# Conditioned transformer block with RWKV mixing, spatial gating and gated FFN

A Trainium2 kernel in Tile, and a series of changes to it. Each change is traced through the code, then its result is given.

The kernel runs one block over 1024 tokens of width 1024: an input projection, RWKV mixing in chunks of 64 beside a spatially gated MLP, a gated output projection, two layer norms and a gated feed-forward network. Large products split each fp32 operand into a high and a low `F32R` part and issue three matmuls per step into PSUM banks from `psA` and `psR`; the feed-forward products also combine blocks of operands so that fewer products are needed. Python generators interleave the tracing of independent work, for example `modrest`, which forms the modulation columns and stores gated `w_out` chunks to `wg_dram`, or `late`, which mixes the projection of one group with the tail of the group before it. Tiles come from pools with a fixed number of slots per tag, such as the five `w` slots of `wp`, and intermediates pass through DRAM tiles such as `y_dram`, `gt_dram`, `wg_dram` and `q_dram`. The framework derives the waits for data from the order in which reads and writes are traced, so a read gets no such wait for a write traced after it.

## The inputs

The reference program's inputs, by name, type and shape:

~~~text
x: float32 [1, 1024, 1024]
c: float32 [1, 1024]
emb_ln_g: float32 [1024]
emb_ln_b: float32 [1024]
w_ada: float32 [1, 1024, 6144]
b_ada: float32 [1, 6144]
w_in: float32 [1, 1024, 2848]
mu_shift: float32 [1, 1824]
sg_ln_g: float32 [1, 512]
sg_ln_b: float32 [1, 512]
w_s: float32 [1, 4, 128, 128]
b_s: float32 [1, 4, 128]
w0: float32 [1, 512]
w_up: float32 [1, 64, 512]
a0: float32 [1, 512]
a_up: float32 [1, 64, 512]
g_up: float32 [1, 160, 512]
k_k: float32 [1, 512]
k_a: float32 [1, 512]
r_k: float32 [1, 8, 64]
lnx_g: float32 [1, 512]
lnx_b: float32 [1, 512]
w_out: float32 [1, 1024, 1024]
ln1_g: float32 [1, 1024]
ln1_b: float32 [1, 1024]
w_ffn_in: float32 [1, 1024, 5632]
w_ffn_out: float32 [1, 2816, 1024]
ln2_g: float32 [1, 1024]
ln2_b: float32 [1, 1024]
~~~

## The kernel

This version passes the check below. Parts that the changes do not touch are left out, as marked.

~~~python
import math
from contextlib import ExitStack
import concourse.bass as bass
import concourse.tile as tile
from concourse import mybir
from concourse.masks import make_identity
from concourse._compat import with_exitstack
F32 = mybir.dt.float32
F32R = mybir.dt.float32r
F16 = mybir.dt.float16
AF = mybir.ActivationFunctionType
ALU = mybir.AluOpType
PSUM = bass.MemoryType.PSUM
DRAM = bass.MemoryType.DRAM
P = 128
S = 1024
D = 1024
NK = D // P
MIX = 512
FFN = 2816
NF = FFN // P
NH = NF // 2
ALPHA = 2.0 ** 0.25
LN_EPS = 1e-5
GN_EPS = 64e-5
KAPPA = math.exp(-0.5)
C = 64
TS = 1024.0
LAG = 24
FILL = 1
FILL2 = 3.6
FILLP = 3.25
LAGL = 24
FILL3 = 3.6
PJ0 = 11
NZ = 7
MIXN = 3
FILLM = 6
WABUF = 4
XBUF = 14
NA = 1
NBB = 2
HRI = 1
WLV = (0,)
NM = 3
NSML = 3
HLG = 9
NCOL = 3
RLATE = 10
MODC = 0.5
GDEL = 7
# ... lines 52 to 55 left out
EB = 0
H2V = (0, 1, 2, 3, 7)
A1G = (0, 2)
OM = ()
OS = ()
OY = 4
OA = 2
KO = (0, 1, 2, 4, 5, 6, 3, 7)
MB = (3, 3, 3, 3)
MP = 8
SD0 = 8
W4, W5 = 7, 5
GELU_A = math.sqrt(2.0 / math.pi)
GELU_B = math.sqrt(0.044715)
@with_exitstack
def kernel_body(ctx, tc, inp, out, dbg=None):
    nc = tc.nc
    dbg = dbg or {}
    V, A, G, T = nc.vector, nc.scalar, nc.gpsimd, nc.tensor
    def dump(name, ap, fn=None):
        if name in dbg:
            d = dbg[name]
            nc.sync.dma_start(fn(d) if fn else d, ap)
    def f(ap):
        return ap.bitcast(F32)
    const = ctx.enter_context(tc.tile_pool(name="const", bufs=1))
    dram = ctx.enter_context(tc.tile_pool(name="dram", bufs=1, space=DRAM))
    wp = ctx.enter_context(tc.tile_pool(name="wp", bufs=5))
    psA = ctx.enter_context(tc.tile_pool(name="psA", bufs=3, space=PSUM))
    psR = ctx.enter_context(tc.tile_pool(name="psR", bufs=5, space=PSUM))
    def pmm(name):
        return psA.tile([P, 512], F32, tag="mm", name=name)
    def pst(name):
        return psR.tile([P, 512], F32, tag="rk", name=name)
    actx = ExitStack()
    ca = actx.enter_context(tc.tile_pool(name="ca", bufs=1))
    y_dram = dram.tile([D, S], F32, name="y_dram")
    x1_dram = dram.tile([S, D], F32, name="x1_dram")
    g_dram = dram.tile([MIX, S], F32, name="g_dram")
    v_dram = dram.tile([S, MIX], F32, name="v_dram")
    w_dram = dram.tile([P, 4, 2, P], F32, name="w_dram")
    gt_dram = dram.tile([16, P], F32, name="gt_dram")
    wg_dram = [[[dram.tile([P, 2, 512], F32, name=f"wg{x}{n}{i}") for i in range(4)] for n in range(2)] for x in range(2)]
    def cst(shape, name, pool=None, dt=F32):
        return (pool or const).tile(shape, dt, tag=name, name=name)
    ident = cst([P, P], "ident")
    make_identity(nc, ident)
    ones1 = cst([P, 1], "ones1")
    G.memset(ones1, 1.0)
# ... lines 105 to 108 left out
    with tc.using_default_side("right"):
        cst([P, 88], "gapr", ctx.enter_context(tc.tile_pool(name="gr", bufs=1)))
        hp = hctx.enter_context(tc.tile_pool(name="hp", bufs=1))
        agp = hctx.enter_context(tc.tile_pool(name="agp", bufs=1))
    hh = hp.tile([P, NK, S], F32R, tag="hh", name="hh")
    hl = hp.tile([P, NK, S], F32R, tag="hl", name="hl")
    ag, ab = (agp.tile([P, D], F32, tag=n, name=n) for n in ("ag", "ab"))
    ra = actx.enter_context(tc.tile_pool(name="ra", bufs=1))
# ... lines 117 to 120 left out
    lora = ra.tile([P, S], F32, tag="lora", name="lora")
    wup = ra.tile([P, MIX], F32, tag="wup", name="wup")
    rkv = actx.enter_context(tc.tile_pool(name="rkv", bufs=NZ))
    sctx = ExitStack()
    st = sctx.enter_context(tc.tile_pool(name="st", bufs=1))
    xs = []
    for t in range(8):
        x = st.tile([P, D], F32, tag="x", name=f"x{t}", bufs=XBUF)
# ... lines 129 to 165 left out
    def cl(n, i=0, w=1):
        return cols[:, row[n] + i:row[n] + i + w]
# ... lines 168 to 173 left out
    def ln_stats(pool, src, n, eps, rstd, nmean, tag, pin=lambda i: i):
        st = pool.tile([P, n // 512, 6], F32, tag=tag + "st", name=tag + "st")
        for i in range(n // 512):
            pin(V.bn_stats(out=st[:, i, :], in_=src[:, i * 512:(i + 1) * 512]))
        mv = pool.tile([P, 2], F32, tag=tag + "mv", name=tag + "mv")
        pin(V.bn_aggr(out=mv, in_=st))
        ve = pool.tile([P, 1], F32, tag=tag + "ve", name=tag + "ve")
# ... lines 181 to 183 left out
    def wload(src, n):
        wr = wp.tile([P, NK, n], F32, tag="w", name="wr")
        nc.sync.dma_start(wr, src.rearrange("(k p) n -> p k n", p=P))
        return wr
    def wsplit(wr, eng=V, alloc=None):
        shape = [int(s) for s in wr.shape]
        alloc = alloc or (lambda name: wp.tile(shape, F32R, tag="w", name=name))
# ... lines 191 to 208 left out
    def drain(gen):
        while True:
            try:
                next(gen)
            except StopIteration as e:
                return e.value
    w_in = inp["w_in"][0]
    w_ada = inp["w_ada"][0]
    def ada(b, pool):
        acc = pool.tile([P, 1024], F32, tag="acc", name="acc", bufs=2)
        for k in range(NK):
            wa = pool.tile([P, 1024], F32, tag="wa", name="wa", bufs=WABUF)
# ... lines 221 to 240 left out
    with sctx:
        pc = pst("pc")
        T.transpose(pc[:, 0:8], stc, ident[0:8, 0:8])
        ct = st.tile([P, 8], F32, tag="ct", name="ct")
# ... lines 245 to 248 left out
        def hrs(hf):
# ... lines 250 to 252 left out
            hr[hf] = [st.tile([P, 2, 512], F32, tag="x", name=f"hr{hf}{k}", bufs=XBUF) for k in range(4)]
# ... lines 254 to 263 left out
        inx = lambda name: st.tile([P, NK, P], F32R, tag="x", name=name, bufs=XBUF)
# ... lines 265 to 283 left out
        wr = wp.tile([P, NK, 96], F32, tag="w", name="wr")
# ... lines 285 to 334 left out
        with masks:
# ... lines 336 to 348 left out
            LV = (1, 2, 4, 8, 16, 32)
# ... lines 350 to 387 left out
        def sx(shape, name, dt=F32):
            return st.tile(shape, dt, tag="x", name=name, bufs=XBUF)
# ... lines 390 to 395 left out
        def shift(pp, z0, z1, m, mi):
            mu, om = cl("mu", mi), omu[:, mi:mi + 1]
            bd = ra.tile([P, 1], F32, tag="bd", name="bd", bufs=2)
# ... lines 399 to 422 left out
        for q in range(4):
            for hf in range(2):
# ... lines 425 to 430 left out
                go = st.tile([P, 512], F32, tag="go", name="go", bufs=2)
                A.activation(go, pg, AF.Copy)
                nc.scalar.dma_start(g_dram[qs, ts], go)
        wsr = st.tile([P, 4, P], F32, tag="wsr", name="wsr")
# ... lines 435 to 437 left out
        wsT = st.tile([P, 4, P], F32, tag="wsT", name="wsT")
        cgd = st.tile([P, 4, P], F32, tag="cgd", name="cgd")
# ... lines 440 to 443 left out
        one2 = st.tile([P, P], F32, tag="one2", name="one2")
# ... lines 445 to 447 left out
        bsr = st.tile([P, 4, P], F32, tag="bsr", name="bsr")
# ... lines 449 to 457 left out
    rw = mctx.enter_context(tc.tile_pool(name="rw", bufs=1))
    T1, T2 = (rw.tile([P, 4, 2, P], F16, tag=n, name=n) for n in ("T1", "T2"))
    for tt in (T1, T2):
        G.memset(tt, 0.0)
    def rt(n, tag, name=None, shape=None, bufs=None, dt=F32):
        return rw.tile(shape or [P, n], dt, tag=tag, name=name or tag, bufs=bufs)
    def proj(q, res):
        for i, nm in enumerate("rkv"):
            c0 = 1024 + i * 512 + q * P
            pp = yield from mm_ws(wsplit(wload(w_in[:, c0:c0 + P], P)), hh, hl, P, pmm)
            z0 = rkv.tile([P, 512], F32, tag="z", name=f"{nm}{q}a")
            z1 = rkv.tile([P, 512], F32, tag="z", name=f"{nm}{q}b")
            shift(pp, z0, z1, P, i * 4 + q)
            res.append((z0, z1))
            yield 0
    def bc(ap, n, w):
        return ap.unsqueeze(1).to_broadcast([P, n, w])
    def rwkv(q, hf, zr, zk, zv, carry):
        def rs(shape, tag, name=None, dt=F32, bufs=2):
            return rw.tile(shape, dt, tag=tag, name=name or tag, bufs=bufs)
# ... lines 478 to 504 left out
        A.activation(Pi, cg, AF.Exp, scale=0.5 * KAPPA)
        pC = rt(8, "pC", bufs=2)
        V.tensor_copy(pC, Pp[:, :, C])
        for _ in range(E0):
            yield
        ps = pst("pn")
        for t in range(4):
            T.matmul(ps[:, 2 * t:2 * t + 2], sq[:, t * P:(t + 1) * P], bo2, start=True, stop=True)
        n8 = rt(8, "n8")
        V.tensor_scalar(out=n8, in0=ps[:, 0:8], scalar1=1e-24, scalar2=None, op0=ALU.max)
        G.tensor_tensor(out=n8, in0=n8, in1=nhalf[:, 0:8], op=ALU.pow)
        nb = rt(0, "t3", "nb", shape=[P, 4, P])
        A.activation(nb.rearrange("p t (h j) -> p (t h) j", h=2), n8.unsqueeze(2).to_broadcast([P, 8, C]), AF.Copy)
        for _ in range(E1):
            yield
        ps = pst("pnb")
        for t in range(4):
            T.transpose(ps[:, t * P:(t + 1) * P], nb[:, t, :], ident)
        kn = rt(512, "t2", "kn")
        V.scalar_tensor_tensor(out=kn, in0=k, scalar=cl("k_k", q), in1=ps, op0=ALU.mult, op1=ALU.mult)
        yield
        if not (q or hf):
            cst([P, 96], "gapw", rw)
        AR = rs([P, 2, 8, C], "AR")
# ... lines 529 to 531 left out
        BK = rt(0, "BK", shape=[P, 4, 4, C])
        Bv, Kv = BK[:, :, 0:4:3, :], BK[:, :, 1:3, :]
        V.tensor_tensor(out=kn, in0=kn, in1=Pi, op=ALU.mult)
        V.tensor_tensor(out=Bv, in0=c42(kn), in1=c42(a3), op=ALU.mult)
        yield
        V.tensor_tensor(out=Kv, in0=c42(kf), in1=c42(Pi), op=ALU.mult)
        rk = rt(512, "t2", "rk")
        V.scalar_tensor_tensor(out=rk, in0=r, scalar=cl("r_k", q), in1=kf, op0=ALU.mult, op1=ALU.mult)
        yield
        def bonus():
            ps = pst("pb")
            T.matmul(ps, bo, rk, start=True, stop=True)
            V.tensor_tensor(out=bn, in0=ps, in1=v, op=ALU.mult)
# ... lines 545 to 548 left out
        AW = rt(0, "AW", shape=[P, 4, 2, P])
        SB = rs([P, 4, 2, 2, 3 * C], "SB")
        UV = rs([P, 4, 2, 2, C], "UV")
        half = [(slice(0, 64), slice(64, 128)), (slice(64, 128), slice(0, 64))]
        ps = pst("ptA")
        for t in range(4):
            T.transpose(ps[:, t * P:(t + 1) * P], AR[:, 0, 2 * t:2 * t + 2, :].rearrange("p c t -> p (c t)"), ident)
        A.activation(AW[:, :, :, 0:C], ps.rearrange("p (t h j) -> p t h j", t=4, h=2), AF.Copy)
        yield
# ... lines 558 to 592 left out
        def each(fn):
            for t in range(4):
                for h in range(2):
                    for p in range(2):
                        fn(slice(p * 64, p * 64 + 64), t, h)
        def v8(ap):
            return ap.rearrange("p t h j -> p (t h) j")
        def ps4(ps):
            return ps.rearrange("p (t h j) -> p t h j", t=4, h=2)
        def v16(name):
            return rt(0, "zy", name, [P, 4, 2, C], 4, F16)
        def q16(name):
            return rt(0, "q16", name, [P, 4, 2, C], 2, F16)
        def mm8(ps, l, r, start=True, stop=True):
            o = ps4(ps)
            each(lambda pp, t, h: T.matmul(o[pp, t, h, :], l[pp, t, h, :], r[pp, t, h, :],
                                                     start=start, stop=stop))
            return ps.rearrange("p (x j) -> p x j", j=C)
# ... lines 611 to 615 left out
        def diag(fn):
            for t in range(4):
                for h in range(2):
                    fn(t, h)
# ... lines 620 to 623 left out
        Y = v16("Y")
        V.tensor_tensor(out=v8(Y), in0=ps.rearrange("p (x j) -> p x j", j=C), in1=bc(lm[1], 8, C), op=ALU.mult)
        G.tensor_tensor(out=v8(Y), in0=v8(Y), in1=bc(i16, 8, C), op=ALU.add)
        Z = v16("Z")
        for e, (pp, _) in enumerate(half):
            G.tensor_tensor(out=Z[pp], in0=T1[pp, :, :, e * C:e * C + C],
                            in1=lmT[pp].unsqueeze(1).unsqueeze(1).to_broadcast([C, 4, 2, C]), op=ALU.mult)
        G.tensor_tensor(out=v8(Z), in0=v8(Z), in1=bc(i16, 8, C), op=ALU.add)
        for m in LV[1:]:
            yield
            ps = pst("q")
            o = ps4(ps)
            diag(lambda t, h: T.matmul(o[:, t, h, :], T1[:, t, h, :], Y[:, t, h, :], start=True, stop=True))
            o = ps.rearrange("p (x j) -> p x j", j=C)
            Q = q16("Q")
            V.tensor_tensor(out=v8(Q), in0=o, in1=bc(lm[m], 8, C), op=ALU.mult)
            yield
            o = mm8(pst("y"), Z, Q)
            Yn = v16("Y")
            V.tensor_tensor(out=v8(Yn), in0=o, in1=v8(Y), op=ALU.add)
            if m == LV[-1]:
                Ym = q16("Ym")
                V.tensor_tensor(out=v8(Ym), in0=v8(Yn), in1=bc(i16, 8, C), op=ALU.subtract)
            o = mm8(pst("z"), Q, Z)
            Zn = v16("Z")
            V.tensor_tensor(out=v8(Zn), in0=o, in1=v8(Z), op=ALU.add)
            Y, Z = Yn, Zn
        yield
        ps = pst("e")
        o = ps4(ps)
        def estep(t, h):
            T.matmul(o[:, t, h, :], T1[:, t, h, :], Y[:, t, h, :], start=True, stop=False)
            T.matmul(o[:, t, h, :], T2[:, t, h, :], Y[:, t, h, :], start=False, stop=True)
        diag(estep)
        E = q16("E")
        V.scalar_tensor_tensor(out=v8(E), in0=v8(Ym), scalar=-TS, in1=ps.rearrange("p (x j) -> p x j", j=C),
                               op0=ALU.mult, op1=ALU.add)
        yield
        ps = pst("w")
        mm8(ps, E, Z)
        W = q16("W")
# ... lines 665 to 668 left out
        def zstep(pp, t, h):
            T.matmul(o2[pp, t, h, :], E[pp, t, h, :], Z[pp, t, h, :], start=True, stop=False)
            T.matmul(o2[pp, t, h, :], E[pp, t, h, :], W[pp, t, h, :], start=False, stop=True)
        each(zstep)
        Z16 = Z
        Z = rt(0, "Zf", "Zf", [P, 4, 2, C])
# ... lines 675 to 685 left out
        AU = rt(0, "AU", shape=[P, 4, 2, C])
# ... lines 687 to 698 left out
        def c64(ps):
            return ps.rearrange("p (c j) -> p c j", j=C)
        G1 = rt(0, "G1", "G1", [P, 4, 2, C])
        RH = rt(0, "RH", "RH", [P, 4, 2, C])
# ... lines 703 to 713 left out
        def hstep(ps, lhs, rhs):
            o = c64(ps)
            for c in range(8):
                for h in range(2):
                    T.matmul(o[h * 64:h * 64 + 64, c, :], lhs(c // 2, c % 2, h), rhs(c // 2, c % 2, h), start=True, stop=True)
# ... lines 719 to 730 left out
        ST = rt(0, "ST", shape=[P, 9, C])
# ... lines 732 to 784 left out
    def projg(c0):
        res = []
        pp = yield from mm_ws(wsplit(wload(w_in[:, c0:c0 + P], P)), hh, hl, P, pmm)
        for ps in pp:
            z = gm.tile([P, 512], F32, tag="gz", name="gz", bufs=2)
# ... lines 790 to 792 left out
    def late(c0, tail, side=iter(())):
        run = None
        for g in range(4):
            gen, i, zz = projg(c0 + g * P), 0, None
            while True:
                try:
                    w = next(gen)
                except StopIteration as e:
                    zz = e.value
                    break
                yield w
                i += 1
                if g == 3 and i >= SD0 and i % 2 == 0:
                    w = next(side, None)
                    if w:
                        yield w
                if run and i >= GDEL and next(run, None) is not None:
                    yield 1
            if run:
                yield from run
            run = tail(g, zz)
        yield from run
    def gmlp_v():
        def tail(g, zz):
            for tp in range(2):
# ... lines 818 to 820 left out
                vs = gm.tile([P, 4, P], F32, tag="gs", name="vs", bufs=2)
# ... lines 822 to 832 left out
    def gmlp_u():
        def tail(g, zz):
            ws = gm.tile([P, 2, P], F32, tag="ws", name="ws")
            nc.sync.dma_start(ws, w_dram[:, g, :, :])
            for tp in range(2):
                vt = gm.tile([P, 4, P], F32, tag="gs", name="vt", bufs=2)
                nc.sync.dma_start(vt, v_dram[tp * 512:tp * 512 + 512, g * P:(g + 1) * P].rearrange("(t p) d -> p t d", p=P))
                for t in range(4):
                    i = 4 * tp + t
# ... lines 842 to 847 left out
                V.scalar_tensor_tensor(out=so, in0=ps.rearrange("p (t w) -> p t w", t=4), scalar=hsg[:, g:g + 1],
                                       in1=bc(ws[:, 1, :], 4, P), op0=ALU.mult, op1=ALU.add)
                so2 = so.rearrange("p t w -> p (t w)")
                G.tensor_tensor(out=so2, in0=so2, in1=zz[tp], op=ALU.mult)
                nc.sync.dma_start(y_dram[g * P:(g + 1) * P, tp * 512:tp * 512 + 512], so2)
                if g == 3 and tp:
                    skipfirst()
                yield 3
        yield from late(0, tail, out_a())
    def gate(i, j):
        pg = pst("pg")
        T.transpose(pg[0:8, 0:P], modc[:, j:j + 8], ident)
        gr = wp.tile([8, P], F32, tag="w", name="gr")
        V.tensor_copy(gr, pg[0:8, 0:P])
        G.dma_start(gt_dram[i * 8:i * 8 + 8, :], gr)
    def gated_w(n, i):
        gh = gm.tile([P, 512], F32, tag="acc", name="gh")
        nc.gpsimd.dma_start(gh, gt_dram[4 * n:4 * n + 4, :].rearrange("r w -> (r w)").unsqueeze(0).to_broadcast([P, 512]))
        wg = wp.tile([P, 2, 512], F32, tag="w", name="wg")
        nc.sync.dma_start(wg, inp["w_out"][0, 2 * i * P:(2 * i + 2) * P, n * 512:n * 512 + 512]
                          .rearrange("(k p) n -> p k n", p=P))
        yield MODC
        while stores:
            stores.pop()()
        for k in range(2):
            G.tensor_tensor(out=wg[:, k, :], in0=wg[:, k, :], in1=gh, op=ALU.mult)
        yield MODC
        hi = wp.tile([P, 2, 512], F32R, tag="w", name="wgh")
        A.activation(hi, wg, AF.Copy)
        V.tensor_tensor(out=wg.bitcast(F32R), in0=wg, in1=f(hi), op=ALU.subtract)
        stores.append(lambda: (nc.sync.dma_start(wg_dram[0][n][i], f(hi)), nc.sync.dma_start(wg_dram[1][n][i], wg)))
    stores = []
    chunks = [(n, i) for n in range(2) for i in range(4)]
    def modrest():
        for j in range(16, 48, 4):
            acc = gm.tile([P, 512], F32, tag="acc", name="acc")
            for k in range(0, NK, 2):
                wa = wp.tile([P, 2, 512], F32, tag="w", name="wa2")
                nc.sync.dma_start(wa, w_ada[k * P:(k + 2) * P, j * P:(j + 4) * P].rearrange("(k p) n -> p k n", p=P))
                for i in range(2):
                    if k + i == 0:
                        V.tensor_scalar(out=acc, in0=wa[:, 0, :], scalar1=csl[:, 0:1], scalar2=None, op0=ALU.mult)
                    else:
                        V.scalar_tensor_tensor(out=acc, in0=wa[:, i, :], scalar=csl[:, k + i:k + i + 1], in1=acc,
                                               op0=ALU.mult, op1=ALU.add)
                yield MODC
                while stores:
                    stores.pop()()
            pm = pst("pm")
            for i in range(4):
                T.matmul(pm[:, i:i + 1], acc[:, i * P:(i + 1) * P], ones1, start=True, stop=True)
            V.tensor_tensor(out=modc[:, j:j + 4], in0=pm[:, 0:4], in1=bada[:, j:j + 4], op=ALU.add)
            if j == 20:
                gate(0, 16)
            for _ in range(0 if j < 24 or j > 40 else 1 if j in (24, 40) else 2):
                yield from gated_w(*chunks.pop(0))
        V.scalar_tensor_tensor(out=s2c, in0=modc[:, 32:40], scalar=1.0, in1=cl("g1", 0, 8), op0=ALU.add, op1=ALU.mult)
        V.scalar_tensor_tensor(out=b2c, in0=modc[:, 32:40], scalar=1.0, in1=cl("b1", 0, 8), op0=ALU.add, op1=ALU.mult)
        V.tensor_tensor(out=b2c, in0=b2c, in1=modc[:, 24:32], op=ALU.add)
        while stores:
            stores.pop()()
        gate(1, 40)
    def outk(t, k):
        i = KO.index(k)
        o, c = i % 4 * 2, i // 4 * 512
        return t[:, o:o + 2, c:c + 512]
    def out_w(k):
        for t, d in zip((hh, hl), wg_dram):
            for n in range(2):
                nc.sync.dma_start(f(outk(t, k))[:, n, :], d[n][k // 2][:, k % 2, :])
    def out_a():
        for k in KO[0:4]:
            out_w(k)
            yield OA
        m0.append(mixout(0))
        next(m0[0])
    def out_b():
        for i, k in enumerate(KO[4:]):
            out_w(k)
            yield OY
            for _ in range(MB[i]):
                yield next(m0[0])
    def mixout(t, wide=None):
        tsl = slice(t * P, (t + 1) * P)
# ... lines 932 to 935 left out
        elif t > 3:
            yh, yl = (bl[0].tile([P, NK, P], F32R, tag=n, name=n) for n in ("yh", "yl"))
            ya, yr = (bl[0].tile([P, 4, P], F32, tag="yr", name="yr") for _ in range(2))
        else:
            ya, yr = (rkv.tile([P, 4, P], F32, tag="z", name="yr") for _ in range(2))
            yh, yl = ([rkv.tile([P, 4, P], F32R, tag="z", name=n) for _ in range(2)] for n in ("yh", "yl"))
        def rows(y, k0, k1):
            return y[:, k0:k1, :] if t > 3 else y[k0 // 4][:, k0 % 4:(k1 - 1) % 4 + 1, :]
        def part(k0, k1, yr):
            nc.sync.dma_start(yr, src[:, k0:k1, :])
            A.activation(rows(yh, k0, k1), yr, AF.Copy)
            V.tensor_tensor(out=rows(yl, k0, k1), in0=yr, in1=f(rows(yh, k0, k1)), op=ALU.subtract)
# ... lines 948 to 955 left out
        for n, i in [(n, i) for kr in ((0, 4), (4, 6), (6, 7), (7, 8)) for n in range(2) for i in range(*kr)]:
# ... lines 957 to 963 left out
            ps = pss[n]
            T.matmul(ps, rows(yh, k, k + 1)[:, 0, :], outk(hh, k)[:, n, :], start=(i == 0), stop=False)
            T.matmul(ps, rows(yh, k, k + 1)[:, 0, :], outk(hl, k)[:, n, :], start=False, stop=False)
            T.matmul(ps, rows(yl, k, k + 1)[:, 0, :], outk(hh, k)[:, n, :], start=False, stop=(k == NK - 1))
            yield 3
        return pss
    bl, m0 = [], []
# ... lines 971 to 973 left out
    def rowload(dst, n):
        nc.sync.dma_start(dst, inp[n].unsqueeze(0).to_broadcast([P, D]))
    def skip(t, x, second):
        nc.sync.dma_start(x, inp["x"][0, t * P:(t + 1) * P, :])
        tc.keep_in_program_order(A.activation(x, x, AF.Identity, bias=nma[:, t:t + 1], scale=rsa[:, t:t + 1]))
        for n, e in ((0, G), (1, second)):
            ns = slice(n * 512, n * 512 + 512)
            tc.keep_in_program_order(e.tensor_tensor(out=x[:, ns], in0=x[:, ns], in1=ag[:, ns], op=ALU.mult))
            e.tensor_tensor(out=x[:, ns], in0=x[:, ns], in1=ab[:, ns], op=ALU.add)
    def norm1(pool, t, x, sk, mo, pin=lambda i: i, mid=()):
# ... lines 984 to 986 left out
        rr = pool.tile([P, 2], F32, tag="rr1", name="rr1")
# ... lines 988 to 997 left out
    def skipfirst():
        sb = rw.tile([P, 3, D], F32, tag="SB", name="rows", bufs=2)
        sk.extend([sb[:, 0, :], sb[:, 1, :], sb[:, 2, :]])
        skip(0, sk[0], G)
    def mixfirst():
        sk.append(rw.tile([P, D], F32, tag="AR", name="xAR", bufs=2))
        nxt = m0[0]
        for t in range(4):
            r = wp.tile([P, D], F32, tag="w", name="mr")
            if t == 3:
                x4.append(wp.tile([P, D], F32, tag="w", name="x4"))
# ... lines 1009 to 1022 left out
        with tc.using_default_side("right"):
            bl.append(wctx.enter_context(tc.tile_pool(name="bl", bufs=1)))
# ... lines 1025 to 1037 left out
    def chain(*g):
        for x in g:
            yield from x
# ... lines 1041 to 1044 left out
        def __init__(self, *gens):
            self.gens = list(gens)
            self.got = 0
# ... lines 1048 to 1054 left out
        def rest(self):
            while self.gens:
                drain(self.gens.pop(0))
            self.got = 0
# ... lines 1059 to 1066 left out
    gm = gmx.enter_context(tc.tile_pool(name="gm", bufs=1))
    vst = gm.tile([P, 8, 4, 6], F32, tag="vst", name="vst")
    vmv = gm.tile([P, 8, 2], F32, tag="vmv", name="vmv")
    vrs, vnm = (gm.tile([P, 8], F32, tag=n, name=n) for n in ("vrs", "vnm"))
# ... lines 1071 to 1108 left out
    early_fo = fctx.enter_context(tc.tile_pool(name="pre", bufs=1)).tile([P, 2, 512], F32, tag="fo", name="fo")
    ap = fi.enter_context(tc.tile_pool(name="ap", bufs=1))
    w4 = fi.enter_context(tc.tile_pool(name="w4", bufs=W4))
    w5 = fi.enter_context(tc.tile_pool(name="w5", bufs=W5))
    sp = fi.enter_context(tc.tile_pool(name="sp", bufs=4))
    a1h, a1l = (ap.tile([P, NK, 512], F32R, tag=n, name=n) for n in ("a1h", "a1l"))
    q_dram = [[dram.tile([min(2, NH - k), P, 1024], F32, name=f"q{j}_{k}")
               for k in range(0, NH, 2)] for j in range(7)]
    pinned = []
    def pin(ins):
        return tc.keep_in_program_order(ins) if pinned else ins
    def pair4(name):
        return w4.tile([P, 2, 512], F32R, tag="w4", name=name)
    keep = tc.keep_in_program_order
    def w5t(name):
        return w5.tile([P, 2, 512], F32R, tag="w5", name=name)
    def comb(src, name, t=None):
        t = pair4(name) if t is None else t
        v = [t[:, i, :].rearrange("p (k n) -> p k n", n=P) for i in range(2)]
        pin(A.activation(v[0], src, AF.Copy))
        pin(V.tensor_tensor(out=v[1], in0=src, in1=f(v[0]), op=ALU.subtract))
        return t
    def tmp(name):
        return ft.tile([P, 512], F32, tag="tmp", name=name, bufs=8)
    def tsub(o, a, b):
        return pin(V.tensor_tensor(out=o, in0=a, in1=b, op=ALU.subtract))
    def tsum(a, b, e):
        t = sp.tile([P, 4, P], F32, tag="ts", name="ts")
        pin(e.tensor_tensor(out=t, in0=a, in1=b, op=ALU.subtract))
        return t
    def part(j, o, src):
        sl = slice(j * P, (j + 1) * P)
        pin(A.activation(a2h[:, o:o + 4, sl], src, AF.Copy))
        yield
        pin(V.tensor_tensor(out=a2l[:, o:o + 4, sl], in0=src, in1=f(a2h)[:, o:o + 4, sl], op=ALU.subtract))
    def parts(o, src):
        for j in range(4):
            drain(part(j, o, src(j)))
# ... lines 1147 to 1151 left out
    class Col:
# ... lines 1153 to 1161 left out
        def load(self, o):
            return wload(w_fi[:, o + self.m * P:o + (self.m + 1) * P], P)
        def comb(self, src):
            return comb(src, "wc", self.pool.tile([P, 2, 512], F32R, tag="w5", name="wc") if self.pool else None)
# ... lines 1166 to 1172 left out
        def first(self, alloc=pmm, w=None):
            self.p1 = self.prod(alloc("p1"), w or comb(self.g0, "wc"), a1h, a1l, O1)
        def copy(self):
            pin(A.activation(self.b, self.p1, AF.Copy))
        def second(self, w=None):
            self.prod(self.p1, w or comb(self.g1, "wc"), a1h, a1l, O2, True)
        def silu(self):
            self.sg = tmp("sg")
            pin(A.activation(self.sg, self.p1, AF.Silu))
# ... lines 1182 to 1186 left out
        def sums2(self, e=None):
            self.t3 = tsum(self.u1, self.u0, e)
            self.t4 = tsum(self.g1, self.t2, e)
# ... lines 1190 to 1260 left out
        def value(self):
            self.f1 = tmp("u4")
            pin(A.activation(self.f1, self.b, AF.Copy))
            pin(V.tensor_tensor(out=self.f1, in0=self.e, in1=self.f1, op=ALU.add))
        def gate(self):
            pin(V.tensor_tensor(out=self.sg, in0=self.b, in1=self.sg, op=ALU.mult))
            self.f0 = self.sg
# ... lines 1268 to 1273 left out
    with ExitStack() as bctx:
        bp = bctx.enter_context(tc.tile_pool(name="bp", bufs=2))
        xs = x4 + [bp.tile([P, D], F32, tag="x", name="xb", bufs=3) for t in range(3)]
        ys = [[p.tile([P, NK, P], dt, tag=n, name="yw") for dt in (F32R, F32R, F32)]
# ... lines 1278 to 1282 left out
        s2 = [sp.tile([P, 4, P], F32, tag="s2", name="s2") for j in range(4)]
        def sums_a(j):
            r, r0 = raw[j + 4], raw[j]
            tsub(r0[:, 0:4, :], r0[:, 0:4, :], r[:, 0:4, :])
            tsub(s2[j], r[:, 4:8, :], r0[:, 0:4, :])
        def sums_b(j):
            r, r0 = raw[j + 4], raw[j]
            pin(V.tensor_tensor(out=r[:, 0:4, :], in0=r[:, 0:4, :], in1=r[:, 4:8, :], op=ALU.add))
            tsub(r0[:, 4:8, :], r0[:, 4:8, :], s2[j])
        def feat(t, x):
            p, n = (w4, "w4") if t < 5 else (w5, "w5")
            r = p.tile([P, NK, P], F32, tag=n, name="h2r")
            raw.append(r)
            for kh in range(2):
                pt = pst("pt2")
                for k in range(4):
                    T.transpose(pt[:, k * P:(k + 1) * P], x[:, (4 * kh + k) * P:(4 * kh + k + 1) * P], ident)
                for k in range(4):
                    kk = 4 * kh + k
                    if kh and t in H2V:
                        pin(V.tensor_scalar(out=r[:, kk, :], in0=pt[:, k * P:(k + 1) * P], scalar1=s2c[:, kk:kk + 1],
                                            scalar2=b2c[:, kk:kk + 1], op0=ALU.mult, op1=ALU.add))
                    else:
                        pin(A.activation(r[:, kk, :], pt[:, k * P:(k + 1) * P], AF.Identity, bias=b2c[:, kk:kk + 1],
                                         scale=s2c[:, kk:kk + 1]))
            if t < 4:
                tsl = slice(t * P, (t + 1) * P)
                A.activation(a1h[:, :, tsl], r, AF.Copy)
                def low():
                    tc.keep_in_program_order((G if t in A1G else V).tensor_tensor(
                        out=a1l[:, :, tsl], in0=r, in1=f(a1h)[:, :, tsl], op=ALU.subtract))
                lows.append(low)
                return
            if t < 6:
                sums_a(t - 4)
                sums_b(t - 4)
        def steps(g, n):
            for _ in range(n):
                next(g)
        nxt, feats, lows = m4[0], 0, []
        for t in range(4):
# ... lines 1324 to 1335 left out
            if t == 3:
# ... lines 1337 to 1342 left out
                w2 = []
                mid = [lambda: w2.append(comb(cs[0].g1, "wc", w5t("wc"))),
                       lambda: w2.append(comb(cs[0].t2, "wc", w5t("wc")))]
            norm1(bp, t + 4, xs[t], xs[t], pss, keep if t in (0, 3) else lambda i: i, mid if t == 3 else ())
            for fn in lows:
                fn()
# ... lines 1349 to 1351 left out
        with tc.using_default_side("right"):
            aq = fi.enter_context(tc.tile_pool(name="aq", bufs=1))
        a2h, a2l = (aq.tile([P, 20, 512], F32R, tag=n, name=n) for n in ("a2h", "a2l"))
        banks += [pst(f"b{i}") for i in range(2)]
        for c in cs:
            c.b = banks[c.m // NH]
        def begin(c, w):
            c.first(w=w)
            T.matmul(c.b, a1h[:, 0, 0:P], a1h[:, 0, :], start=True, stop=True)
        begin(cs[0], w1[0])
        sums_a(2)
        g = [part(j, 16, s2[j]) for j in range(4)]
        next(g[0])
        begin(cs[1], w1[1])
        cs[0].copy()
        feat(7, xs[3])
        next(g[1])
        sums_a(3)
# ... lines 1370 to 1372 left out
        w21 = comb(cs[1].g1, "wc")
        drain(g[2])
        cs[1].copy()
        cs[0].second(w2[0])
        cs[0].w6 = w2[1]
        next(g[3])
        drain(g[3])
        cs[1].second(w21)
# ... lines 1381 to 1383 left out
    ft = fi.enter_context(tc.tile_pool(name="ft", bufs=1))
# ... lines 1385 to 1387 left out
    def split2(pool, tag, src, name, t=None):
        if t is None:
            t = pool.tile([P, 2, 512], F32R, tag=tag, name=name)
        pin(A.activation(t[:, 0, :], src, AF.Copy))
        pin(V.tensor_tensor(out=t[:, 1, :], in0=src, in1=f(t[:, 0, :]), op=ALU.subtract))
        return t
    sub = lambda o, a, b: pin(V.tensor_tensor(out=o, in0=a, in1=b, op=ALU.subtract))
    cs += [None] * (len(order) - 4)
    tails = []
    def hook():
        if tails and next(tails[0], True):
            tails.pop(0)
    class Put:
        def __init__(self, j, kk, t):
            self.j, self.kk, self.t = j, kk, t
            self.q = w5.tile([P, 2, 512], F32R, tag="w5", name="qp")
            pin(A.activation(self.q[:, 0, :], t, AF.Copy))
        def end(self):
            q = self.q
            pin(V.tensor_tensor(out=q[:, 1, :], in0=self.t, in1=f(q[:, 0, :]), op=ALU.subtract))
            nc.sync.dma_start(q_dram[self.j][self.kk // 2][self.kk % 2], f(q).rearrange("p i n -> p (i n)"))
# ... lines 1409 to 1429 left out
    for i, m in enumerate(order):
        c = cs[i]
        def make(i=i):
            if 4 <= i + 2 < len(order):
                cs[i + 2] = Col(order[i + 2], True)
# ... lines 1435 to 1440 left out
        if i == len(order) - 4:
            nc.sync.dma_start(early_fo, w_fo[0:2 * P, 0:512].rearrange("(k p) n -> p k n", p=P))
        if i % 2 == 0:
            lo = c
            tails.append(lower(m % NH, lo))
        else:
            tails.append(upper(m % NH, lo, c))
    c.finish()
    while tails:
        hook()
    pinned.clear()
    def qload(t, j, kk, q):
        q.dma_start(f(t).rearrange("p i n -> p (i n)"), q_dram[j][kk // 2][kk % 2])
        return t
    def wtile(name, dt=F32R):
        return wp.tile([P, 2, 512], dt, tag="w", name=name)
    fps = [qload(wtile("fp"), QA11, i, nc.scalar) for i in range(3)]
    fi.close()
    with ExitStack() as octx:
        ob = octx.enter_context(tc.tile_pool(name="ob", bufs=1))
        B11 = ob.tile([P, NH, 512], F32, tag="b11", name="b11")
        ahead = [(fps[i], split2(ob, "s", early_fo[:, i, :], "ws", ob.tile([P, 2, 512], F32R, tag="s", name="ws", bufs=2)))
                 for i in range(2)]
        ring = octx.enter_context(tc.tile_pool(name="ring", bufs=4))
        nring = [0]
        def rtile(name):
            nring[0] += 1
            return (ring if nring[0] % 3 else ob).tile([P, 2, 512], F32R, tag="s", name=name, bufs=4 if nring[0] % 3 else 2)
        op = octx.enter_context(tc.tile_pool(name="op", bufs=1))
        R = [op.tile([P, D], F32, tag=f"r{t}", name=f"r{t}") for t in range(8)]
        gt2, lg, lb = (op.tile([P, D], F32, tag=n, name=n) for n in ("gt2", "lg", "lb"))
        s1, s5 = (op.tile([P, 4, 512], F32, tag=n, name=n) for n in ("s1", "s5"))
        cst([P, 752], "gapo", op)
        bw = octx.enter_context(tc.tile_pool(name="bw", bufs=1))
        B12, B21, B22 = (bw.tile([P, NH, 512], F32, tag=n, name=n) for n in ("b12", "b21", "b22"))
        half = lambda n: slice(n * 512, n * 512 + 512)
        def wfo(t, i, j, k0, k1, q=nc.scalar):
            q.dma_start(t[:, k0:k1, :], w_fo[(i * NH + k0) * P:(i * NH + k1) * P, half(j)]
                              .rearrange("(k p) n -> p k n", p=P))
        def stile(name):
            return bw.tile([P, 4, 512], F32, tag="s", name=name)
        st2 = op.tile([P, 8, 2, 6], F32, tag="st2", name="st2")
        pending = []
        bulk = []
        def b11(k):
            return early_fo[:, k, :] if k < 2 else B11[:, k, :]
        def product(q, w, pss, more=False, pre=None, tail=0, done=None, every=2, ahead=(), dq=nc.sync, now=False):
            last = []
            def mm(t, kk, fs, ws):
                ts = slice(t * P, (t + 1) * P)
                T.matmul(pss[t], fs[:, 0, ts], ws[:, 0, :], start=kk == 0 and not more, stop=False,
                         skip_group_check=more)
                T.matmul(pss[t], fs[:, 0, ts], ws[:, 1, :], start=False, stop=False, skip_group_check=more)
                T.matmul(pss[t], fs[:, 1, ts], ws[:, 0, :], start=False, stop=kk == NH - 1, skip_group_check=more)
            for kk in range(NH):
                if bulk:
                    for fn in bulk.pop(0):
                        fn()
                if pre:
                    pre(kk)
                for at, g in pending:
                    if kk >= at:
                        next(g, None)
                if kk < len(ahead):
                    fs, ws = ahead[kk]
                else:
                    fs = fps.pop(0) if fps else qload(wtile("fp") if kk < NH - tail + 5 else rtile("fp"), q, kk, dq)
                    if kk == NH - tail:
                        wt = [p.tile([P, 5, 2, 512], F32R, tag=n, name="wt") for p, n in ((ob, "b11"), (bw, "b12"))]
                    j = kk - NH + tail
                    ws = split2(ring, "s", w[:, kk, :], "ws", wt[j // 5][:, j % 5] if j >= 0 and tail else rtile("ws"))
                if kk >= NH - tail:
                    last.append((kk, fs, ws))
                    continue
                for t in range(4):
                    mm(t, kk, fs, ws)
            for at, g in pending:
                if at == 0 or tail:
                    drain(g)
            pending[:] = [(0, g) for at, g in pending if at and not tail]
            for t in range(4):
                for x in last:
                    mm(t, *x)
                g = done(t, pss[t])
                if tail:
                    drain(g)
                    continue
                if now:
                    next(g)
                pending.append((1 + every * t, g))
        psa = [pmm("fo") if t < 3 else pst("fo") for t in range(4)]
        psb = [pst("fo") for t in range(4)]
        def add(e, o, a, b, op=ALU.add):
            tc.keep_in_program_order(e.tensor_tensor(out=o, in0=a, in1=b, op=op))
        def norm2(t):
            r2 = R[t]
            mv = op.tile([P, 2], F32, tag="omv", name="omv", bufs=2)
            V.bn_aggr(out=mv, in_=st2[:, t, :, :])
            ve = op.tile([P, 1], F32, tag="ove", name="ove", bufs=2)
            V.tensor_scalar(out=ve, in0=mv[:, 1:2], scalar1=LN_EPS, scalar2=None, op0=ALU.add)
            rr = op.tile([P, 1], F32, tag="orr", name="orr", bufs=2)
            G.tensor_tensor(out=rr, in0=ve, in1=nhalf[:, 0:1], op=ALU.pow)
            for n in range(2):
                V.scalar_tensor_tensor(out=r2[:, half(n)], in0=r2[:, half(n)], scalar=mv[:, 0:1], in1=lg[:, half(n)],
                                       op0=ALU.subtract, op1=ALU.mult)
                yield
            for n in range(2):
                V.scalar_tensor_tensor(out=r2[:, half(n)], in0=r2[:, half(n)], scalar=rr, in1=lb[:, half(n)],
                                       op0=ALU.mult, op1=ALU.add)
                (G if t < 4 else nc.sync).dma_start(out[0, t * P:(t + 1) * P, half(n)], r2[:, half(n)])
                yield
        def stats(t, n):
            V.bn_stats(out=st2[:, t, n, :], in_=R[t][:, half(n)])
        def rows(*l):
            for dst, src in l:
                nc.scalar.dma_start(dst, src.unsqueeze(0).to_broadcast([P, D]))
        for k in range(2, NH, 2):
            wfo(B11, 0, 0, k, min(k + 2, NH), G)
        diff = lambda o, a, b, k: add(V, o[:, k, :], a[:, k, :], b[:, k, :], ALU.subtract)
        gab = stile("gab").rearrange("p (i a) n -> p i (a n)", i=2)
        u4 = stile("u4")
        def temp():
            return op.tile([P, 512], F32, tag="v", name="v", bufs=2)
# ... lines 1564 to 1568 left out
        def copied(dst):
            def done(t, ps):
                A.activation(dst[:, t, :], ps, AF.Copy)
                yield
            return done
        def row(t, i, j, k0, k1):
            return lambda: wfo(t, i, j, k0, min(k1, NH))
        def xrow(t):
            return lambda: nc.scalar.dma_start(R[t], x1_dram[t * P:(t + 1) * P, :])
        gain = lambda: rows((gab[:, 0, :], inp["ln1_g"][0]))
        bias = lambda: rows((gab[:, 1, :], inp["ln1_b"][0]))
        gate2 = lambda: rows((gt2, gt_dram[8:16, :].rearrange("r w -> (r w)")))
        b12, b21, b22 = ([row(t, i, j, k, k + 2) for k in range(0, NH, 2)] for t, i, j in ((B12, 0, 1), (B21, 1, 0), (B22, 1, 1)))
        bulk += [[], [], [], [], b12[0:1],
                 b12[1:2], b12[2:3], b12[3:4], b12[4:5], b12[5:6], [gain],
                 [bias], b21[0:1], [], [xrow(0)], b21[1:2], [xrow(1)], b21[2:3], [xrow(2)], b21[3:4], [xrow(3)], b21[4:5],
                 b21[5:6], [xrow(4)], b22[0:1], b22[1:2], [xrow(5)], b22[2:3], b22[3:4], b22[4:5], b22[5:6], [gate2], [xrow(6)],
# ... lines 1586 to 1591 left out
        def two(k, k0, o, a, b):
            for x in range(2 * (k - k0), min(2 * (k - k0) + 2, NH)):
                if x >= 0:
                    diff(o, a, b, x)
        del fps[0:2]
        fps += [qload(wtile("fp"), QA11, i, nc.scalar) for i in range(3, 5)]
        product(QA11, B11, psa, ahead=ahead, dq=nc.scalar, done=copied(s1))
        def pre5(k):
            add(V, B11[:, k, :], B12[:, k, :], b11(k), ALU.subtract)
            if k == 4:
                A.activation(gab, gab, AF.Copy, scale=ALPHA)
            if k in (7, 9):
                pending.append((0, skip2(k // 2 - 3)))
        product(QS1, B11, psb, pre=pre5, done=copied(s5))
        def pre2(k):
            if k in (0, 2, 5, 9):
                pending.append((0, skip2(2 + (0, 2, 5, 9).index(k))))
            two(k, 5, B11, B22, B11)
        def done2(t, ps):
            yield from gated(t, 0, ps)
            yield
            stats(t, 0)
# ... lines 1614 to 1659 left out
_INS = ['x', 'c', 'emb_ln_g', 'emb_ln_b', 'w_ada', 'b_ada', 'w_in', 'mu_shift', 'sg_ln_g', 'sg_ln_b', 'w_s', 'b_s',
        'w0', 'w_up', 'a0', 'a_up', 'g_up', 'k_k', 'k_a', 'r_k', 'lnx_g', 'lnx_b', 'w_out', 'ln1_g', 'ln1_b',
        'w_ffn_in', 'w_ffn_out', 'ln2_g', 'ln2_b']
_OUTS = [((1, 1024, 1024), 'float32')]
def kernel(**inputs):
# ... lines 1665 to 1671 left out
    for name in _INS:
        a = _np.ascontiguousarray(inputs[name])
        arrays[f"in_{name}_dram"] = a
        args[name] = nc.dram_tensor(f"in_{name}_dram", a.shape, _mybir.dt.from_np(a.dtype), kind="ExternalInput").ap()
    outs = []
    for i, (shape, dtype) in enumerate(_OUTS):
        dt = _mybir.dt.from_np(_np.dtype(dtype))
        outs.append(nc.dram_tensor(f"out_{i}_dram", shape, dt, kind="ExternalOutput").ap())
# ... lines 1680 to 1684 left out
~~~

## The check

Each version is built for the chip and then run in the instruction-level simulator with its race detector on. The run must end, and the outputs must be finite and agree with the reference within bounds. A version can fail by a data race (a PSUM bank conflict among them), a semaphore race, a deadlock, NaN or inf, wrong values, a read of memory that it has not written, or a refusal by the build. The simulator fills memory that was never written with NaN and refuses most reads of bytes that still belong to an earlier tile. Tile gives a tile its slot at its first write; tiles of one tag take their slots in the order in which the code first writes them, while other ready work may be reordered; a deadlock over slots is found when the kernel is built.

## Change 1, to the kernel above

~~~diff
--- before.py
+++ after.py
@@ -1358,26 +1358,26 @@
         def begin(c, w):
             c.first(w=w)
             T.matmul(c.b, a1h[:, 0, 0:P], a1h[:, 0, :], start=True, stop=True)
+            c.copy()
         begin(cs[0], w1[0])
         sums_a(2)
         g = [part(j, 16, s2[j]) for j in range(4)]
         next(g[0])
-        begin(cs[1], w1[1])
-        cs[0].copy()
-        feat(7, xs[3])
         next(g[1])
-        sums_a(3)
         drain(g[0])
         next(g[2])
         drain(g[1])
-        w21 = comb(cs[1].g1, "wc")
+        begin(cs[1], w1[1])
+        w2 = comb(cs[0].g1, "wc")
         drain(g[2])
-        cs[1].copy()
-        cs[0].second(w2[0])
-        cs[0].w6 = w2[1]
+        cs[0].second(w2)
+        feat(7, xs[3])
+        sums_a(3)
         next(g[3])
+        cs[0].pool = w5
         drain(g[3])
-        cs[1].second(w21)
+        cs[0].w6 = cs[0].comb(cs[0].t2)
+        cs[1].second()
         sums_b(2)
         sums_b(3)
     dump("x1", x1_dram)
~~~

The change moves `copy` into `begin`, starts `cs[1]` later, puts `feat(7, xs[3])` and `sums_a(3)` after `cs[0].second`, and builds the weights for `second` and `w6` anew there. Two things are to be checked: whether the `w4` and `w5` slots the reordered tiles need come free without waiting on later work, and whether each `copy` reads `p1` before `second` accumulates onto it.

`w4` has `W4` = 7 slots, and `feat` puts the five `h2r` tiles with `t < 5` there. The block draws two more pairs through `pair4`: `w2 = comb(cs[0].g1, "wc")` and the `comb` inside `cs[1].second()`. Both are traced after the two `begin` calls, whose products read `w1[0]` and `w1[1]`, so any slot those pairs hold is released by earlier work. `w5` has 5 slots: after the three `yw` tiles that `ys` places there, three `h2r` tiles and two pairs from `mid` take slots, then `cs[0].w6` as the ninth tile. Rebinding `w2` leaves the `mid` pairs without a reader in the block, so they free once written. `sums_a(3)` still fills `s2[3]` before `next(g[3])`. No slot waits on later work.

`begin` traces `first` into `p1`, then a `start=True` matmul into `c.b`, then `copy` from `p1` to `c.b`. Each column's `second` is traced later, so its matmuls wait for that read. The Trainium skill's PSUM page states that ScalarE writes leave `has_written` alone, so `c.b` keeps the bits its matmul set.

Verdict: it passes the check.

Result: the version passed the check.

## Change 2, to the kernel above

~~~diff
--- before.py
+++ after.py
@@ -95,7 +95,6 @@
     v_dram = dram.tile([S, MIX], F32, name="v_dram")
     w_dram = dram.tile([P, 4, 2, P], F32, name="w_dram")
     gt_dram = dram.tile([16, P], F32, name="gt_dram")
-    wg_dram = [[[dram.tile([P, 2, 512], F32, name=f"wg{x}{n}{i}") for i in range(4)] for n in range(2)] for x in range(2)]
     def cst(shape, name, pool=None, dt=F32):
         return (pool or const).tile(shape, dt, tag=name, name=name)
     ident = cst([P, P], "ident")
@@ -854,30 +853,6 @@
                     skipfirst()
                 yield 3
         yield from late(0, tail, out_a())
-    def gate(i, j):
-        pg = pst("pg")
-        T.transpose(pg[0:8, 0:P], modc[:, j:j + 8], ident)
-        gr = wp.tile([8, P], F32, tag="w", name="gr")
-        V.tensor_copy(gr, pg[0:8, 0:P])
-        G.dma_start(gt_dram[i * 8:i * 8 + 8, :], gr)
-    def gated_w(n, i):
-        gh = gm.tile([P, 512], F32, tag="acc", name="gh")
-        nc.gpsimd.dma_start(gh, gt_dram[4 * n:4 * n + 4, :].rearrange("r w -> (r w)").unsqueeze(0).to_broadcast([P, 512]))
-        wg = wp.tile([P, 2, 512], F32, tag="w", name="wg")
-        nc.sync.dma_start(wg, inp["w_out"][0, 2 * i * P:(2 * i + 2) * P, n * 512:n * 512 + 512]
-                          .rearrange("(k p) n -> p k n", p=P))
-        yield MODC
-        while stores:
-            stores.pop()()
-        for k in range(2):
-            G.tensor_tensor(out=wg[:, k, :], in0=wg[:, k, :], in1=gh, op=ALU.mult)
-        yield MODC
-        hi = wp.tile([P, 2, 512], F32R, tag="w", name="wgh")
-        A.activation(hi, wg, AF.Copy)
-        V.tensor_tensor(out=wg.bitcast(F32R), in0=wg, in1=f(hi), op=ALU.subtract)
-        stores.append(lambda: (nc.sync.dma_start(wg_dram[0][n][i], f(hi)), nc.sync.dma_start(wg_dram[1][n][i], wg)))
-    stores = []
-    chunks = [(n, i) for n in range(2) for i in range(4)]
     def modrest():
         for j in range(16, 48, 4):
             acc = gm.tile([P, 512], F32, tag="acc", name="acc")
@@ -891,30 +866,33 @@
                         V.scalar_tensor_tensor(out=acc, in0=wa[:, i, :], scalar=csl[:, k + i:k + i + 1], in1=acc,
                                                op0=ALU.mult, op1=ALU.add)
                 yield MODC
-                while stores:
-                    stores.pop()()
             pm = pst("pm")
             for i in range(4):
                 T.matmul(pm[:, i:i + 1], acc[:, i * P:(i + 1) * P], ones1, start=True, stop=True)
             V.tensor_tensor(out=modc[:, j:j + 4], in0=pm[:, 0:4], in1=bada[:, j:j + 4], op=ALU.add)
-            if j == 20:
-                gate(0, 16)
-            for _ in range(0 if j < 24 or j > 40 else 1 if j in (24, 40) else 2):
-                yield from gated_w(*chunks.pop(0))
         V.scalar_tensor_tensor(out=s2c, in0=modc[:, 32:40], scalar=1.0, in1=cl("g1", 0, 8), op0=ALU.add, op1=ALU.mult)
         V.scalar_tensor_tensor(out=b2c, in0=modc[:, 32:40], scalar=1.0, in1=cl("b1", 0, 8), op0=ALU.add, op1=ALU.mult)
         V.tensor_tensor(out=b2c, in0=b2c, in1=modc[:, 24:32], op=ALU.add)
-        while stores:
-            stores.pop()()
-        gate(1, 40)
+        for i, j in ((0, 16), (1, 40)):
+            pg = pst("pg")
+            T.transpose(pg[0:8, 0:P], modc[:, j:j + 8], ident)
+            gr = wp.tile([8, P], F32, tag="w", name="gr")
+            V.tensor_copy(gr, pg[0:8, 0:P])
+            G.dma_start(gt_dram[i * 8:i * 8 + 8, :], gr)
     def outk(t, k):
         i = KO.index(k)
         o, c = i % 4 * 2, i // 4 * 512
         return t[:, o:o + 2, c:c + 512]
     def out_w(k):
-        for t, d in zip((hh, hl), wg_dram):
-            for n in range(2):
-                nc.sync.dma_start(f(outk(t, k))[:, n, :], d[n][k // 2][:, k % 2, :])
+        if not gt1:
+            gt1.append(wp.tile([P, D], F32, tag="w", name="gt1"))
+            nc.gpsimd.dma_start(gt1[0], gt_dram[0:8, :].rearrange("r w -> (r w)").unsqueeze(0).to_broadcast([P, D]))
+        wr = wp.tile([P, D], F32, tag="w", name="wor")
+        nc.sync.dma_start(wr, inp["w_out"][0, k * P:(k + 1) * P, :])
+        V.tensor_tensor(out=wr, in0=wr, in1=gt1[0], op=ALU.mult)
+        w2 = wr.rearrange("p (n w) -> p n w", n=2)
+        A.activation(outk(hh, k), w2, AF.Copy)
+        V.tensor_tensor(out=outk(hl, k), in0=w2, in1=f(outk(hh, k)), op=ALU.subtract)
     def out_a():
         for k in KO[0:4]:
             out_w(k)
@@ -967,7 +945,7 @@
             T.matmul(ps, rows(yl, k, k + 1)[:, 0, :], outk(hh, k)[:, n, :], start=False, stop=(k == NK - 1))
             yield 3
         return pss
-    bl, m0 = [], []
+    bl, gt1, m0 = [], [], []
     early, x4 = [], []
     m4 = []
     rsa, nma = cst([P, 8], "rsa"), cst([P, 8], "nma")
@@ -1554,8 +1532,8 @@
         def rows(*l):
             for dst, src in l:
                 nc.scalar.dma_start(dst, src.unsqueeze(0).to_broadcast([P, D]))
-        for k in range(2, NH, 2):
-            wfo(B11, 0, 0, k, min(k + 2, NH), G)
+        wfo(B11, 0, 0, 2, 4)
+        wfo(B11, 0, 0, 4, 6)
         diff = lambda o, a, b, k: add(V, o[:, k, :], a[:, k, :], b[:, k, :], ALU.subtract)
         gab = stile("gab").rearrange("p (i a) n -> p i (a n)", i=2)
         u4 = stile("u4")
@@ -1579,7 +1557,7 @@
         bias = lambda: rows((gab[:, 1, :], inp["ln1_b"][0]))
         gate2 = lambda: rows((gt2, gt_dram[8:16, :].rearrange("r w -> (r w)")))
         b12, b21, b22 = ([row(t, i, j, k, k + 2) for k in range(0, NH, 2)] for t, i, j in ((B12, 0, 1), (B21, 1, 0), (B22, 1, 1)))
-        bulk += [[], [], [], [], b12[0:1],
+        bulk += [[row(B11, 0, 0, 6, 8)], [row(B11, 0, 0, 8, 10)], [row(B11, 0, 0, 10, 11)], [], b12[0:1],
                  b12[1:2], b12[2:3], b12[3:4], b12[4:5], b12[5:6], [gain],
                  [bias], b21[0:1], [], [xrow(0)], b21[1:2], [xrow(1)], b21[2:3], [xrow(2)], b21[3:4], [xrow(3)], b21[4:5],
                  b21[5:6], [xrow(4)], b22[0:1], b22[1:2], [xrow(5)], b22[2:3], b22[3:4], b22[4:5], b22[5:6], [gate2], [xrow(6)],
@@ -1593,8 +1571,6 @@
             for x in range(2 * (k - k0), min(2 * (k - k0) + 2, NH)):
                 if x >= 0:
                     diff(o, a, b, x)
-        del fps[0:2]
-        fps += [qload(wtile("fp"), QA11, i, nc.scalar) for i in range(3, 5)]
         product(QA11, B11, psa, ahead=ahead, dq=nc.scalar, done=copied(s1))
         def pre5(k):
             add(V, B11[:, k, :], B12[:, k, :], b11(k), ALU.subtract)
~~~

The change removes `wg_dram` and gates `w_out` inside `out_w` with a resident `gt1`, spreads the `B11` loads through `bulk`, and drops the trimming and refilling of `fps`. Two things are to be checked: whether `gt1` can keep its `wp` slot until the last `out_w` without blocking other `w` tiles, and whether each `fps` entry `product` pops is the `QA11` chunk of its `kk`.

`wp` has `bufs=5`. `gt1` is written once, under `if not gt1:`, and each of the eight `out_w` calls reads it in `V.tensor_tensor(out=wr, in0=wr, in1=gt1[0], op=ALU.mult)`. It holds one slot over those calls. Each `wor` tile is loaded, scaled, copied and subtracted inside its own call, so its slot returns without needing a later call. Four slots keep rotating, and nothing waits in a circle.

`fps` is filled by `range(3)` with `QA11` chunks 0, 1 and 2. `ahead` takes `fps[0]` and `fps[1]` by index, which removes nothing, and the diff deletes `del fps[0:2]`. When `product(QA11, B11, psa, ahead=ahead, ...)` starts, the list is still 0, 1, 2.

At `kk` = 0 and 1 `ahead[kk]` is used. At `kk` = 2, 3, 4 `fps.pop(0)` returns chunks 0, 1, 2, while `ws` is split from `w[:, kk, :]`, rows 2, 3, 4. From `kk` = 5 `qload` fetches chunk `kk`. Chunks 3 and 4 never enter, three rows meet the wrong chunk, and `copied(s1)` carries finite but wrong sums to the output.

Verdict: it gives wrong values.

Result: the version gave wrong values.

~~~text
output 0 (1, 1024, 1024): relative error 6.590e-02 (under 2e-2 is asked for); farthest at (0, 134, 530): 0.06469765305519104 for 0.7330265641212463
~~~

## Change 3, to the kernel above

~~~diff
--- before.py
+++ after.py
@@ -867,8 +867,6 @@
         nc.sync.dma_start(wg, inp["w_out"][0, 2 * i * P:(2 * i + 2) * P, n * 512:n * 512 + 512]
                           .rearrange("(k p) n -> p k n", p=P))
         yield MODC
-        while stores:
-            stores.pop()()
         for k in range(2):
             G.tensor_tensor(out=wg[:, k, :], in0=wg[:, k, :], in1=gh, op=ALU.mult)
         yield MODC
@@ -891,21 +889,17 @@
                         V.scalar_tensor_tensor(out=acc, in0=wa[:, i, :], scalar=csl[:, k + i:k + i + 1], in1=acc,
                                                op0=ALU.mult, op1=ALU.add)
                 yield MODC
-                while stores:
-                    stores.pop()()
             pm = pst("pm")
             for i in range(4):
                 T.matmul(pm[:, i:i + 1], acc[:, i * P:(i + 1) * P], ones1, start=True, stop=True)
             V.tensor_tensor(out=modc[:, j:j + 4], in0=pm[:, 0:4], in1=bada[:, j:j + 4], op=ALU.add)
             if j == 20:
                 gate(0, 16)
-            for _ in range(0 if j < 24 or j > 40 else 1 if j in (24, 40) else 2):
+            for _ in range(0 if j < 24 else 1 if j < 40 else 2):
                 yield from gated_w(*chunks.pop(0))
         V.scalar_tensor_tensor(out=s2c, in0=modc[:, 32:40], scalar=1.0, in1=cl("g1", 0, 8), op0=ALU.add, op1=ALU.mult)
         V.scalar_tensor_tensor(out=b2c, in0=modc[:, 32:40], scalar=1.0, in1=cl("b1", 0, 8), op0=ALU.add, op1=ALU.mult)
         V.tensor_tensor(out=b2c, in0=b2c, in1=modc[:, 24:32], op=ALU.add)
-        while stores:
-            stores.pop()()
         gate(1, 40)
     def outk(t, k):
         i = KO.index(k)
~~~

The change removes the three loops in `modrest` and `gated_w` that pop and call entries of `stores`, and redistributes the `gated_w` calls over `j`. Two things are to be checked: whether the new counts take all eight entries of `chunks` before `modrest` ends, and whether every lambda appended to `stores` is called before `out_w` reads its `wg_dram` tiles.

`range(16, 48, 4)` gives eight values of `j`. The new count is 0 at 16 and 20, 1 at 24, 28, 32 and 36, and 2 at 40 and 44: 4 + 4 = 8 calls of `gated_w`. `chunks` has 2 × 4 = 8 entries, so all are taken before `s2c` is formed.

Each `gated_w` ends in `stores.append(lambda: ...)`. Both `nc.sync.dma_start` calls into `wg_dram[0][n][i]` and `wg_dram[1][n][i]` sit in the lambda's body, so appending issues nothing. The calls were made by `stores.pop()()` in three loops: in `gated_w`, after each `yield MODC` of `modrest`, and before `gate(1, 40)`. The diff deletes all three, so the eight lambdas only pile up in the list.

`out_a` begins with `out_w(0)`. `zip((hh, hl), wg_dram)` yields `hh` with `wg_dram[0]`, and `n` = 0 reads `wg_dram[0][0][0][:, 0, :]`, 128 × 512 elements. No store to that tile has been traced, so the load waits for none. The simulator holds NaN there, and this first load reads it.

Verdict: it produces NaN or inf.

Result: the version produced NaN or inf.

~~~text
NonfiniteError: wg000_78 has 65536 nan elements, 100%
~~~

## Change 4, to the kernel above

~~~diff
--- before.py
+++ after.py
@@ -95,7 +95,6 @@
     v_dram = dram.tile([S, MIX], F32, name="v_dram")
     w_dram = dram.tile([P, 4, 2, P], F32, name="w_dram")
     gt_dram = dram.tile([16, P], F32, name="gt_dram")
-    wg_dram = [[[dram.tile([P, 2, 512], F32, name=f"wg{x}{n}{i}") for i in range(4)] for n in range(2)] for x in range(2)]
     def cst(shape, name, pool=None, dt=F32):
         return (pool or const).tile(shape, dt, tag=name, name=name)
     ident = cst([P, P], "ident")
@@ -854,30 +853,6 @@
                     skipfirst()
                 yield 3
         yield from late(0, tail, out_a())
-    def gate(i, j):
-        pg = pst("pg")
-        T.transpose(pg[0:8, 0:P], modc[:, j:j + 8], ident)
-        gr = wp.tile([8, P], F32, tag="w", name="gr")
-        V.tensor_copy(gr, pg[0:8, 0:P])
-        G.dma_start(gt_dram[i * 8:i * 8 + 8, :], gr)
-    def gated_w(n, i):
-        gh = gm.tile([P, 512], F32, tag="acc", name="gh")
-        nc.gpsimd.dma_start(gh, gt_dram[4 * n:4 * n + 4, :].rearrange("r w -> (r w)").unsqueeze(0).to_broadcast([P, 512]))
-        wg = wp.tile([P, 2, 512], F32, tag="w", name="wg")
-        nc.sync.dma_start(wg, inp["w_out"][0, 2 * i * P:(2 * i + 2) * P, n * 512:n * 512 + 512]
-                          .rearrange("(k p) n -> p k n", p=P))
-        yield MODC
-        while stores:
-            stores.pop()()
-        for k in range(2):
-            G.tensor_tensor(out=wg[:, k, :], in0=wg[:, k, :], in1=gh, op=ALU.mult)
-        yield MODC
-        hi = wp.tile([P, 2, 512], F32R, tag="w", name="wgh")
-        A.activation(hi, wg, AF.Copy)
-        V.tensor_tensor(out=wg.bitcast(F32R), in0=wg, in1=f(hi), op=ALU.subtract)
-        stores.append(lambda: (nc.sync.dma_start(wg_dram[0][n][i], f(hi)), nc.sync.dma_start(wg_dram[1][n][i], wg)))
-    stores = []
-    chunks = [(n, i) for n in range(2) for i in range(4)]
     def modrest():
         for j in range(16, 48, 4):
             acc = gm.tile([P, 512], F32, tag="acc", name="acc")
@@ -891,30 +866,33 @@
                         V.scalar_tensor_tensor(out=acc, in0=wa[:, i, :], scalar=csl[:, k + i:k + i + 1], in1=acc,
                                                op0=ALU.mult, op1=ALU.add)
                 yield MODC
-                while stores:
-                    stores.pop()()
             pm = pst("pm")
             for i in range(4):
                 T.matmul(pm[:, i:i + 1], acc[:, i * P:(i + 1) * P], ones1, start=True, stop=True)
             V.tensor_tensor(out=modc[:, j:j + 4], in0=pm[:, 0:4], in1=bada[:, j:j + 4], op=ALU.add)
-            if j == 20:
-                gate(0, 16)
-            for _ in range(0 if j < 24 or j > 40 else 1 if j in (24, 40) else 2):
-                yield from gated_w(*chunks.pop(0))
         V.scalar_tensor_tensor(out=s2c, in0=modc[:, 32:40], scalar=1.0, in1=cl("g1", 0, 8), op0=ALU.add, op1=ALU.mult)
         V.scalar_tensor_tensor(out=b2c, in0=modc[:, 32:40], scalar=1.0, in1=cl("b1", 0, 8), op0=ALU.add, op1=ALU.mult)
         V.tensor_tensor(out=b2c, in0=b2c, in1=modc[:, 24:32], op=ALU.add)
-        while stores:
-            stores.pop()()
-        gate(1, 40)
+        for i, j in ((0, 16), (1, 40)):
+            pg = pst("pg")
+            T.transpose(pg[0:8, 0:P], modc[:, j:j + 8], ident)
+            gr = wp.tile([8, P], F32, tag="w", name="gr")
+            V.tensor_copy(gr, pg[0:8, 0:P])
+            G.dma_start(gt_dram[i * 8:i * 8 + 8, :], gr)
     def outk(t, k):
         i = KO.index(k)
         o, c = i % 4 * 2, i // 4 * 512
         return t[:, o:o + 2, c:c + 512]
     def out_w(k):
-        for t, d in zip((hh, hl), wg_dram):
-            for n in range(2):
-                nc.sync.dma_start(f(outk(t, k))[:, n, :], d[n][k // 2][:, k % 2, :])
+        if not gt1:
+            gt1.append(wp.tile([P, D], F32, tag="w", name="gt1"))
+            nc.gpsimd.dma_start(gt1[0], gt_dram[0:8, :].rearrange("r w -> (r w)").unsqueeze(0).to_broadcast([P, D]))
+        wr = wp.tile([P, D], F32, tag="w", name="wor")
+        nc.sync.dma_start(wr, inp["w_out"][0, k * P:(k + 1) * P, :])
+        V.tensor_tensor(out=wr, in0=wr, in1=gt1[0], op=ALU.mult)
+        w2 = wr.rearrange("p (n w) -> p n w", n=2)
+        A.activation(outk(hh, k), w2, AF.Copy)
+        V.tensor_tensor(out=outk(hl, k), in0=w2, in1=f(outk(hh, k)), op=ALU.subtract)
     def out_a():
         for k in KO[0:4]:
             out_w(k)
@@ -967,7 +945,7 @@
             T.matmul(ps, rows(yl, k, k + 1)[:, 0, :], outk(hh, k)[:, n, :], start=False, stop=(k == NK - 1))
             yield 3
         return pss
-    bl, m0 = [], []
+    bl, gt1, m0 = [], [], []
     early, x4 = [], []
     m4 = []
     rsa, nma = cst([P, 8], "rsa"), cst([P, 8], "nma")
@@ -1454,7 +1432,7 @@
         return t
     def wtile(name, dt=F32R):
         return wp.tile([P, 2, 512], dt, tag="w", name=name)
-    fps = [qload(wtile("fp"), QA11, i, nc.scalar) for i in range(3)]
+    fps = [qload(wtile("fp"), QA11, i, nc.scalar) for i in range(5)]
     fi.close()
     with ExitStack() as octx:
         ob = octx.enter_context(tc.tile_pool(name="ob", bufs=1))
@@ -1554,8 +1532,8 @@
         def rows(*l):
             for dst, src in l:
                 nc.scalar.dma_start(dst, src.unsqueeze(0).to_broadcast([P, D]))
-        for k in range(2, NH, 2):
-            wfo(B11, 0, 0, k, min(k + 2, NH), G)
+        wfo(B11, 0, 0, 2, 4)
+        wfo(B11, 0, 0, 4, 6)
         diff = lambda o, a, b, k: add(V, o[:, k, :], a[:, k, :], b[:, k, :], ALU.subtract)
         gab = stile("gab").rearrange("p (i a) n -> p i (a n)", i=2)
         u4 = stile("u4")
@@ -1579,7 +1557,7 @@
         bias = lambda: rows((gab[:, 1, :], inp["ln1_b"][0]))
         gate2 = lambda: rows((gt2, gt_dram[8:16, :].rearrange("r w -> (r w)")))
         b12, b21, b22 = ([row(t, i, j, k, k + 2) for k in range(0, NH, 2)] for t, i, j in ((B12, 0, 1), (B21, 1, 0), (B22, 1, 1)))
-        bulk += [[], [], [], [], b12[0:1],
+        bulk += [[row(B11, 0, 0, 6, 8)], [row(B11, 0, 0, 8, 10)], [row(B11, 0, 0, 10, 11)], [], b12[0:1],
                  b12[1:2], b12[2:3], b12[3:4], b12[4:5], b12[5:6], [gain],
                  [bias], b21[0:1], [], [xrow(0)], b21[1:2], [xrow(1)], b21[2:3], [xrow(2)], b21[3:4], [xrow(3)], b21[4:5],
                  b21[5:6], [xrow(4)], b22[0:1], b22[1:2], [xrow(5)], b22[2:3], b22[3:4], b22[4:5], b22[5:6], [gate2], [xrow(6)],
@@ -1593,8 +1571,6 @@
             for x in range(2 * (k - k0), min(2 * (k - k0) + 2, NH)):
                 if x >= 0:
                     diff(o, a, b, x)
-        del fps[0:2]
-        fps += [qload(wtile("fp"), QA11, i, nc.scalar) for i in range(3, 5)]
         product(QA11, B11, psa, ahead=ahead, dq=nc.scalar, done=copied(s1))
         def pre5(k):
             add(V, B11[:, k, :], B12[:, k, :], b11(k), ALU.subtract)
~~~

The change gates `w_out` inside `out_w` with `gt1` instead of through `wg_dram`, loads five `fps` tiles before `fi.close()` without later trimming, and moves `B11` loads into `bulk`. Two things are to be checked: whether the `QA11` chunk `product` pops from `fps` after `ahead` matches its `kk`, and whether the five `fp` tiles and `gt1` find `wp` slots without a circular wait.

`fps` is filled by `range(5)` with `QA11` chunks 0 to 4. `ahead` takes `fps[0]` and `fps[1]` by index and leaves both in the list, and `del fps[0:2]` is deleted. In `product`, `kk` = 0 and 1 use `ahead[kk]`. At `kk` = 2 to 6 `fps.pop(0)` returns chunks 0, 1, 2, 3, 4, so each step multiplies chunk `kk - 2` by a `ws` split from `w[:, kk, :]`. Only at `kk` = 7 is the list empty, and `qload` fetches chunk 7. Chunks 0 and 1 enter twice, chunks 5 and 6 not at all, and rows 2 to 6 of `B11` meet the wrong chunk.

`wp` has five slots, and the five `fp` tiles fill them. `gt1` is last read by the last `out_w`, which `mixout` needs for its matmuls on `outk(hh, k)`, well before the feed-forward part. The sixth tile, at `kk` = 7, can take the slot of chunk 0, last read at `kk` = 2. No circle forms; the build runs, and `copied(s1)` passes finite wrong sums on to the output.

Verdict: it gives wrong values.

Result: the version gave wrong values.

~~~text
output 0 (1, 1024, 1024): relative error 8.399e-02 (under 2e-2 is asked for); farthest at (0, 962, 643): 0.17702952027320862 for -0.7283585667610168
~~~
